# A change to a kernel

A Trainium2 kernel in raw Bass. Each change is traced through the code before it is run; then its result is given, and at the end why.

## The inputs

From the reference program:

~~~python
D_MODEL = 1024
BATCH = 1
SEQ = 256
DEPTH = 2
HEAD_DIM = 64
RET_DIM = D_MODEL // 4
RET_HEADS = RET_DIM // HEAD_DIM
RET_CHUNK = 128
SSD_DIM = D_MODEL // 2
SSD_HEADS = SSD_DIM // HEAD_DIM
SSD_GROUPS = 2
SSD_STATE = 64
SSD_CONV = 4
SSD_CHUNK = 128
SSD_CONV_DIM = SSD_DIM + 2 * SSD_GROUPS * SSD_STATE
SWA_DIM = D_MODEL // 4
SWA_HEADS = SWA_DIM // HEAD_DIM
SWA_KV_HEADS = 2
SWA_KV_DIM = SWA_KV_HEADS * HEAD_DIM
WINDOW = 128
REL_BUCKETS = 32
REL_MAX_DIST = WINDOW
MIX_DIM = RET_DIM + SSD_DIM + SWA_DIM
IN_SIZES = (RET_DIM, RET_DIM, RET_DIM, RET_DIM,
            SSD_DIM, SSD_CONV_DIM, SSD_HEADS,
            SWA_DIM, SWA_KV_DIM, SWA_KV_DIM)
IN_DIM = sum(IN_SIZES)
D_FF = 2816
N_EXPERTS = 8
TOP_K = 2
D_FF_EXPERT = 3584
N_DENSE = (DEPTH + 1) // 2
N_MOE = DEPTH // 2
DEEPNORM_ALPHA = (2 * DEPTH) ** 0.25
DEEPNORM_BETA = (8 * DEPTH) ** -0.25
LN_EPS = 1e-5
CHUNK = 64
N_MEM = 256
MLSTM_HEADS = 4
MLSTM_WIDTH = D_MODEL
QKV_BLOCK = 4
MLSTM_CONV = 4
def setup_inputs(seed=0):
    out = dict(first_inputs(seed))
    for name, value in second_inputs(seed + 1).items():
        if name != "x":
            out[name + "_2"] = value
    return out
def setup_inputs(seed=0):
    import zlib
    import numpy as np
    out = dict(_drawn_inputs(seed))
    spreads = {}
    factors = {'conv_b': 3.517,
     'ssd_norm_w': 2.783,
     'sinks': 7.304,
     'router_b': 4.965,
     'ml_conv_b_2': 3.308,
     'ml_norm_g_2': 6.043,
     'ml_skip_2': 8.0,
     'cv_ln_g_2': 4.883,
     'cv_ln_b_2': 5.718,
     'cv_b_pw_2': 3.518,
     'norm_x_2': 8.0,
     'norm_mem_2': 8.0,
     'norm_ffn_2': 2.706,
     'ffn_b_up_2': 2.691,
     'ffn_dw_b_2': 2.776,
     'final_norm_2': 2.786}
    for name, (base, spread) in spreads.items():
        noise = np.random.default_rng([zlib.crc32(name.encode()), seed]).standard_normal(out[name].shape)
        drawn = base * np.exp(spread * noise) if base else spread * noise
        out[name] = __import__('jax').numpy.asarray(drawn.astype(out[name].dtype))
    for name, factor in factors.items():
        out[name] = (out[name] * factor).astype(out[name].dtype)
    return out
~~~

## The kernel

This version passes the check below. Parts that the changes do not touch are left out, as marked.

~~~python
import math
import numpy as np
import concourse.bass as bass
from concourse import mybir
from contextlib import ExitStack
F32 = mybir.dt.float32
F32R = mybir.dt.float32r
I32 = mybir.dt.int32
ACT = mybir.ActivationFunctionType
ALU = mybir.AluOpType
AX = mybir.AxisListType.X
AP = bass.AP
D = 1024
S = 256
# ... lines 15 to 80 left out
N_PAIRS = 11
def downs(p):
    if p < N_PAIRS - 2:
        return (p - 1,) if p else ()
    return {N_PAIRS - 2: (), N_PAIRS - 1: (N_PAIRS - 3,), N_PAIRS: (N_PAIRS - 2, N_PAIRS - 1)}[p]
def u_ffn(wg, wu, wd, up0, key):
    out = []
    for p in range(N_PAIRS + 1):
        if p < N_PAIRS:
# ... lines 90 to 104 left out
def stream_plan(A):
    out = []
    for l in range(2):
# ... lines 108 to 113 left out
        if l == 0:
            out += u_ffn(A["ffn_w_gate"][0], A["ffn_w_up"][0], A["ffn_w_down"][0], 0, "ffn")
# ... lines 116 to 161 left out
def emit_program(nc, ctx, A, out):
# ... lines 163 to 181 left out
    PS = ctx.enter_context(nc.psum_tensor("PS", [128, 8, 512], F32))
# ... lines 183 to 231 left out
    pe_res, act_res, dve_res = sig("pe_res"), sig("act_res"), sig("dve_res")
    act_ffn, dve_ffn = sig("act_ffn"), sig("dve_ffn")
# ... lines 234 to 280 left out
    ring, slot_of, before, held = [0, 1], [], [], {}
# ... lines 282 to 323 left out
    def split_hi(a):
        n = cursor["hi"]
        cursor["hi"] += 1
        if n < len(halved):
            i = halved[n]
            a.wait_ge(*raw[slot_of[i]](i))
            if n >= NH:
                a.wait_ge(*used(halved[n - NH]))
            a.activation(HI[:, n % NH, 0:size(i)], raw_at(i), ACT.Copy).then_inc(*hi.up(i))
    def split_lo(v):
        m = cursor["lo"]
        cursor["lo"] += 1
        if m < len(halved):
            i = halved[m]
            n = size(i)
            v.wait_ge(*hi(i))
            v.tensor_tensor(LO[:, m % NH, 0:n], raw_at(i), HI[:, m % NH, 0:n].bitcast(F32), ALU.subtract).then_inc(
                *lo.up(i))
# ... lines 342 to 425 left out
    def turn(t, parts):
        for d, s_ in parts:
# ... lines 428 to 637 left out
            o += n
        for tile, dst, src in row_dmas:
            if tile:
                a.dma_start(dst, src).then_inc(*par.up())
        a.wait_ge(*dve_front("ones"))
        a.dma_start(relb[0:32, :], A["rel_bias"]).then_inc(*hot.up())
        a.dma_start(HOT[0:33, :], A["cst"][0:33, C_HOT:C_N]).then_inc(*hot.up())
        a.wait_ge(*pe_front("param", 0))
        a.activation(PC[:, 0:128], PS[:, 0, 0:128], ACT.Copy).then_inc(*act_front.up("param", 0))
        a.wait_ge(*pe_front("small"))
        a.activation(posf, PS[:, 2, 128:130], ACT.Copy)
        a.activation(view(dtb, [1, 80]), PS[:, 2, 0:80], ACT.Copy).then_inc(*act_front.up("small"))
        a.wait_ge(*act_front.last())
        a.activation(alog, alog, ACT.Exp).then_inc(*act_front.up("alog"))
        a.wait_ge(*pe_front("param", 1))
        a.activation(PC[:, 128:late_at], PS[:, 1, 0:late_at - 128], ACT.Copy).then_inc(*act_front.up("param", 1))
        for h in range(4):
            a.wait_ge(*pe_front("bias", h))
            a.activation(RB[:, h, :], PS[:, 4 + h % 3, 0:384], ACT.Copy).then_inc(*act_front.up("bias", h))
        split_hi(a)
        split_hi(a)
    def act_rotary(a):
        a.wait_ge(*pool_mix("angle"))
        a.activation(SIN, ang, ACT.Sin).then_inc(*act_front.up("sin"))
        a.activation(COS, ang, ACT.Sin, scale=0.5).then_inc(*act_front.up("cos"))
    def act_bias_out(a):
        a.wait_ge(*act_front("bias", 3))
        a.dma_start(scr[:].rearrange("h p n -> p h n"), RB).then_inc(*bias_out.up())
    def act_bias_in(a):
        a.wait_ge(*bias_out.all())
        scr0 = scr[0, 0:1, 0:1]
        for h in range(4):
            a.dma_start(BT[:, h, :], AP(scr0.tensor, h * 128 * 384 + 127, [[383, 128], [1, 256]])).then_inc(*bias_in.up())
    def pool_rotary(g):
        g.wait_ge(*act_front("small"))
        g.wait_ge(*cst0.all())
        for k in range(2):
            z = g.tensor_scalar(ang[:, k, :], CST[:, C_INV:C_INV + 32], posf[:, k:k + 1], None, ALU.mult)
        z.then_inc(*pool_mix.up())
        g.wait_ge(*pool_mix.last())
        magic = 12582912.0
        g.tensor_scalar(kk, ang, 1.0 / (2 * math.pi), magic, ALU.mult, ALU.add).then_inc(*pool_mix.up())
        g.wait_ge(*pool_mix.last())
        g.tensor_scalar(kk, kk, magic, None, ALU.subtract).then_inc(*pool_mix.up())
        c1 = 6.28125
        c2 = float((np.array([2 * math.pi - c1], np.float32).view(np.uint32) & np.uint32(0xFFFFF000)).view(np.float32)[0])
        for cc in (c1, c2, 2 * math.pi - c1 - c2):
            g.wait_ge(*pool_mix.last())
            g.tensor_scalar(turns, kk, cc, None, ALU.mult).then_inc(*pool_mix.up())
            g.wait_ge(*pool_mix.last())
            g.tensor_tensor(ang, ang, turns, ALU.subtract).then_inc(*pool_mix.up())
        g.wait_ge(*pool_mix.last())
        g.tensor_scalar(ang, ang, math.pi, -math.pi, ALU.min, ALU.max).then_inc(*pool_mix.up("angle"))
    def dve_front_program(v):
        v.memset(ONER, 1.0)
        v.memset(relb[0:64, :], 1.0).then_inc(*dve_front.up("ones"))
        for m in range(8):
            ada_step(v, m)
            if m == 1:
                v.wait_ge(*small.all())
                v.tensor_copy(POSF, POSI).then_inc(*dve_front.up("posrow"))
        split_lo(v)
        dve_ada_first(v, 6)
        split_lo(v)
    def dve_cosine(v):
        v.wait_ge(*act_front("cos"))
        v.tensor_tensor(COS, COS, COS, ALU.mult).then_inc(*dve_front.up())
        v.wait_ge(*dve_front.last())
        v.tensor_scalar(COS, COS, -2.0, 1.0, ALU.mult, ALU.add).then_inc(*dve_front.up("rotary"))
    def act_late_params(a, n):
        if n == 0:
            a.wait_ge(*dve_fm(("f", 0), "lo", 3))
            a.dma_start(WR[:, :, :], A["router_w"][0].rearrange("(c p) n -> p c n", p=128)).then_inc(*misc.up())
        for dst, src in late_dmas[n::7]:
            a.dma_start(dst, src).then_inc(*par_late.up())
    def pe_late_params(t, g):
        if g == 0:
            t.wait_ge(*par_late.all())
        if g == 2:
            t.wait_ge(*act_front("late", 0))
# ... lines 718 to 725 stand in the diff
    DG = ar(5120, 8, 128)
    def dve_diag(v, tag, cols):
        for c in range(8):
            z = v.tensor_scalar(DG[:, c, :], ident, cols[:, c:c + 1], None, ALU.mult)
        z.then_inc(*dve_res.up("diag", tag))
    def pe_rows(t, tag):
        t.wait_ge(*dve_res("diag", tag))
        for h in range(2):
            for c in range(4):
                z = t.matmul(PS[:, h, 128 * c:128 * c + 128], ones, DG[:, 4 * h + c, :], start=True, stop=True)
            z.then_inc(*pe_res.up("rows", tag, h))
    def act_rows(a, tag, dst):
        for h in range(2):
            a.wait_ge(*pe_res("rows", tag, h))
            a.activation(dst[:, 512 * h:512 * h + 512], PS[:, h, :], ACT.Copy).then_inc(*act_res.up("rows", tag, h))
    LNR = ar(2048, 2, 1024)
    GB = ar(4096, 1024)
    TT = ar(0, 2, 1024)
    def sp_gains(s, l, j):
        for q, nm in enumerate(("ln_g", "ln_b")):
            s.dma_start((LG2, LB2)[q] if l + j == 2 else LNR[:, q, :], AP(A[nm].tensor, A[nm].offset + (2 * l + j) * D, [[0, 128], [1, D]])).then_inc(
                *gains.up(l, j, q))
    def act_residual(a, l, j):
        act_rows(a, (l, j), GB)
    def dve_residual(v, l, j, key, between):
        v.wait_ge(*act_res("rows", (l, j), 1))
        for k in range(2):
            for nb in range(2):
                ns, q = slice(512 * nb, 512 * nb + 512), 2 * k + nb
                v.wait_ge(*bank_done(key, q))
                v.tensor_tensor(TT[:, k, ns], PS[:, 4 + q, :], GB[:, ns], ALU.mult).then_inc(*dve_res.up())
                v.wait_ge(*dve_res.last())
                v.scalar_tensor_tensor(X[:, k, ns], X[:, k, ns], ALPHA, TT[:, k, ns], ALU.mult, ALU.add).then_inc(
                    *dve_res.up())
                v.wait_ge(*dve_res.last())
                v.bn_stats(STT[:, k, 6 * nb:6 * nb + 6], X[:, k, ns]).then_inc(*dve_res.up())
            v.wait_ge(*dve_res.last())
            v.bn_aggr(MV[:, k, :], STT[:, k, 0:12]).then_inc(*dve_res.up("var", l, j, k))
        between()
        for k in range(2):
            v.wait_ge(*pool_rs("res", l, j, k))
            for nb in range(2):
                xs = X[:, k, 512 * nb:512 * nb + 512]
                z = v.tensor_scalar(xs, xs, MV[:, k, 0:1], RS[:, k:k + 1], ALU.subtract, ALU.mult)
                z.then_inc(*(dve_res.up("z", l, j, nb) if k else dve_res.up()))
    def dve_gains(v, l, j, k):
        v.wait_ge(*dve_res("z", l, j, 1))
        v.wait_ge(*gains(l, j, 1))
        v.tensor_tensor(X[:, k, :], X[:, k, :], LNR[:, 0, :], ALU.mult).then_inc(*dve_res.up())
        v.wait_ge(*dve_res.last())
        v.tensor_tensor(X[:, k, :], X[:, k, :], LNR[:, 1, :], ALU.add).then_inc(*dve_res.up("x", l, j, k))
    def dve_combine(v, l, j):
        nl, sc, sh = ((0, 32, 24), (1, 8, 0), (1, 32, 24))[2 * l + j]
        v.tensor_tensor(HSC, pcols(f"ln_g{l}{j}", 8), MOD[:, nl, sc:sc + 8], ALU.mult)
        v.tensor_tensor(HSH, pcols(f"ln_b{l}{j}", 8), MOD[:, nl, sc:sc + 8], ALU.mult).then_inc(*dve_res.up())
        v.wait_ge(*dve_res.last())
        v.tensor_tensor(HSH, HSH, MOD[:, nl, sh:sh + 8], ALU.add).then_inc(*dve_res.up("combined", l, j))
    R = ar(6144, 2, 1024)
    SZ = ar(8192, 2, 512)
    XP = ar(9216, 6, 259)
    XC1 = ar(10770, 6, 256)
    QK = ar(12306, 4, 256)
    AVD = ar(13330, 2, 136)
    XS = ar(13602, 2, 512)
    XD = ar(14626, 2, 512)
    QT1 = ar(15650, 4, 256)
    FV, FDT = ar(15650, 256), ar(15906, 256)
    E8 = ar(0, 8, 384)
    RT = ar(3072, 4, 384)
    LG = ar(4608, 4, 384)
    PT1 = ar(9216, 4, 384)
    O8, O8s = ar(15650, 8, 64), ar(16162, 8, 64)
    m8, v8 = SMT[:, 0:8], SMT[:, 8:16]
    DTt, AA, T8, U8, CS, CSN = [SMT[:, 16 + 16 * i:32 + 16 * i] for i in range(6)]
    m4 = SMT[:, 112:116]
    mx, ng, den, ek = [SMT[:, 128 + 8 * i:136 + 8 * i] for i in range(4)]
    def halves(a):
        return a.rearrange("p (t h) -> p t h", t=2)
    def pe_mixer1(t, l):
        if l == 0:
# ... lines 806 to 969 left out
    def act_mixer1(a, l):
# ... lines 971 to 1076 left out
        act_residual(a, l, 0)
# ... lines 1078 to 1088 left out
    def dve_mixer1(v, l):
# ... lines 1090 to 1210 left out
        ada()
        split_lo(v)
        ada()
        v.wait_ge(*act_mix("xs", l, 3))
        v.tensor_tensor(XD.rearrange("p t (h d) -> p t h d", h=8), XS.rearrange("p t (h d) -> p t h d", h=8),
                        view(DTt, [8, 2], [1, 8], [0, 64]), ALU.mult).then_inc(*dve_mix.up("xd", l))
        v.wait_ge(*act_mix("probs", l))
        v.wait_ge(*act_mix("ek", l))
        v.tensor_tensor(den, den, ek, ALU.add).then_inc(*dve_mix.up())
        v.wait_ge(*dve_mix.last())
        v.reciprocal(den, den).then_inc(*dve_mix.up("den", l))
        decay(4)
        decay(5)
        ret_decay(0)
        ret_decay(1)
        ada()
        split_lo(v)
        ada()
        decay(6)
        decay(7)
        ret_decay(2)
        ret_decay(3)
        ada()
        split_lo(v)
        h8 = lambda a: a.rearrange("p t (h d) -> p t h d", h=8)
        v.wait_ge(*dve_mix("xd", l))
        v.tensor_tensor(h8(XS), h8(XS), view(dsk[:, l, :], [0, 2], [1, 8], [0, 64]), ALU.mult).then_inc(*dve_mix.up("skip", l))
        gate(0)
        gate(1)
        ada()
        v.wait_ge(*pe_mix("inner", l))
        po = PS[:, 6, :].rearrange("p (a b) -> p a b", a=8)
        v.tensor_reduce(m8, po, AX, ALU.add).then_inc(*dve_mix.up())
        v.wait_ge(*dve_mix.last())
        v.tensor_scalar(m8, m8, 1.0 / 64, None, ALU.mult).then_inc(*dve_mix.up())
        v.wait_ge(*dve_mix.last())
        v.tensor_tensor(O8, po, every8(m8), ALU.subtract).then_inc(*dve_mix.up())
        v.wait_ge(*dve_mix.last())
        v.tensor_tensor(O8s, O8, O8, ALU.mult).then_inc(*dve_mix.up())
        v.wait_ge(*dve_mix.last())
        v.tensor_reduce(v8, O8s, AX, ALU.add).then_inc(*dve_mix.up())
        v.wait_ge(*dve_mix.last())
        v.tensor_scalar(v8, v8, 1.0 / 64, None, ALU.mult).then_inc(*dve_mix.up("retvar", l))
        v.wait_ge(*act_mix("rg", l))
        v.wait_ge(*pe_mix("pv", l))
        v.wait_ge(*dve_mix("den", l))
        R4 = R[:, :, 768:1024].rearrange("p t (h d) -> p t h d", h=4)
        v.wait_ge(*pool_rs("ret", l))
        v.tensor_tensor(O8, O8, every8(v8), ALU.mult).then_inc(*dve_mix.up())
        v.wait_ge(*dve_mix.last())
        v.tensor_tensor(R[:, :, 0:256], R[:, :, 768:1024], O8.rearrange("p (t h) d -> p t (h d)", t=2),
                        ALU.mult).then_inc(*dve_mix.up("retout", l))
        v.wait_ge(*dve_mix.last())
        v.tensor_tensor(R4, PS[:, 7, :].rearrange("p (t h d) -> p t h d", t=2, h=4), view(den, [4, 2], [1, 4], [0, 64]),
                        ALU.mult).then_inc(*dve_mix.up("swa", l))
        dve_diag(v, (l, 0), MOD[:, l, 16:24])
        v.wait_ge(*dve_mix("skip", l))
        for k in range(2):
            v.wait_ge(*pe_mix("y", l, k))
            v.tensor_tensor(XS[:, k, :], PS[:, 4 + k, :], XS[:, k, :], ALU.add).then_inc(*dve_mix.up())
            v.wait_ge(*act_ev(f"in{l}r2", k))
            v.wait_ge(*dve_mix.last())
            v.tensor_tensor(XS[:, k, :], XS[:, k, :], SZ[:, k, :], ALU.mult).then_inc(*dve_mix.up("gated", l, k))
        split_lo(v)
        ada()
        v.wait_ge(*pool_rs("ssd", l))
        v.tensor_tensor(R[:, :, 256:768].rearrange("p t (g d) -> p t g d", g=2),
                        XS.rearrange("p t (g d) -> p t g d", g=2), view(m4, [2, 2], [1, 2], [0, 256]),
                        ALU.mult).then_inc(*dve_mix.up("ssd", l))
        dve_fm_scaled(v, ("mix", l), [2, 3, 0, 1], X2H, X2L, lambda c: pcol(f"ssd_norm{l}", c - 2) if 2 <= c < 6 else None,
                      MIXED)
        if l == 1:
            dve_combine(v, 1, 0)
            v.wait_ge(*dve_res("combined", 1, 0))
            dve_diag(v, "scale", HSC)
        split_lo(v)
        if l == 1:
            v.wait_ge(*pe_res("rows", "scale", 1))
            dve_diag(v, "shift", HSH)
        split_lo(v)
# ... lines 1291 to 1303 stand in the diff
    HF = ar(7168, 2, 512)
    PD = ar(4096, 2, 4, 258)
    CV = ar(6160, 2, 4, 256)
    def pe_ffn(t, key, tag, free_g, free_u, done, before_end, paired=False):
        n = 0
        for p in range(N_PAIRS + 1):
            if p < N_PAIRS:
                for half, nm in ((0, "g"), (1, "u")):
                    i, b = CH[key + nm][p], (p % 2) * 2 + half
                    t.wait_ge(*lo(i))
                    if p > 1:
                        t.wait_ge(*(free_u(p - 2) if half else free_g(p - 2)))
                    if p + half == 0:
                        for q in range(4):
                            t.wait_ge(*dve_fm(tag, "lo", q))
                            mm_fm(t, i, b, X1H, X1L, 0, (2 * q, 2 * q + 1))
                    else:
                        mm_fm(t, i, b, X1H, X1L, 0, range(8))
                    mm_fm(t, i, b, X1H, X1L, 1, range(8)).then_inc(*used.up(i))
                    done(n, p)
                    n += 1
            if p == N_PAIRS and paired:
                before_end()
                pair = CH[key + "d"][N_PAIRS - 2:]
                for q, i in zip(downs(p), pair):
                    t.wait_ge(*lo(i))
                    t.wait_ge(*dve_ffn(key, "lo", q))
                mm_down_pair(t, pair, lambda n, c: RH3[:, (N_PAIRS - 2 + n) % 3, c, :],
                             lambda n, c: RL3[:, (N_PAIRS - 2 + n) % 3, c, :], [4, 5, 6, 7], key + "d").then_inc(
                    *used.up(pair[1]))
            for q in downs(p) if p < N_PAIRS or not paired else ():
                i = CH[key + "d"][q]
                t.wait_ge(*lo(i))
                t.wait_ge(*dve_ffn(key, "lo", q))
                if q == N_PAIRS - 1:
                    before_end()
                mm_down(t, i, lambda c: RH3[:, q % 3, c, :], lambda c: RL3[:, q % 3, c, :], [4, 5, 6, 7], q == 0,
                        q == N_PAIRS - 1, key + "d").then_inc(*used.up(i))
                done(n, p)
                n += 1
    def act_hidden(a, key, p, src):
        a.wait_ge(*dve_ffn(key, "hid", p))
        if p > 2:
            a.wait_ge(*used(CH[key + "d"][p - 3]))
        a.activation(RH3[:, p % 3].rearrange("p c n -> p (c n)"), src, ACT.Copy).then_inc(*act_ffn.up(key, "hi", p))
    def dve_hidden(v, key, p, src):
        v.wait_ge(*act_ffn(key, "hi", p))
        v.tensor_tensor(RL3[:, p % 3].rearrange("p c n -> p (c n)"), src,
                        RH3[:, p % 3].rearrange("p c n -> p (c n)").bitcast(F32), ALU.subtract).then_inc(
            *dve_ffn.up(key, "lo", p))
    def ada_of(n):
        return ADA1 + n - (n > 8) - (n > 17) - (n > 26)
    MEM, MSQ, MT = ar(8192, 2, 1024), ar(10240, 2, 1024), ar(13602, 8, 256)
    MEM_BANKS = (0, 1, 3, 2)
    mem_cols = nc.dram_tensor("scr_mem", [128, 2048], F32)
    def sp_memory(s):
        s.wait_ge(*dve_ada("step", len(ADA) - 1))
        for k in range(2):
            s.dma_start(MEM[:, k, :], A["mem_2"][0, 128 * k:128 * k + 128, :]).then_inc(*mem_in.up(k))
    def act_memory_squares(a):
        act_squares(a, MEM, lambda k, ns: MSQ[:, k, ns], lambda q: mem_in(1), "mem")
    def dve_memory(v):
        v.wait_ge(*pool_rs("rms", "mem"))
        dve_scale(v, MEM, MEM, RSM, "mem")
    def pe_memory(t):
        t.wait_ge(*dve_two("normed", 1, "mem"))
        t.wait_ge(*act_res("rows", (0, 1), 1))
        for cp in range(4):
            if cp > 1:
                t.wait_ge(*act_front("late", (1, 2)[cp - 2]))
            turn(t, [(PS[:, MEM_BANKS[cp], 256 * ci + 128 * tt:256 * ci + 128 * tt + 128],
                      MEM[:, tt, 128 * (2 * cp + ci):128 * (2 * cp + ci) + 128])
                     for ci in range(2) for tt in range(2)]).then_inc(*pe_fm.up("mem", cp))
    def act_memory(a):
        for cp in range(4):
            a.wait_ge(*pe_fm("mem", cp))
            a.activation(MT[:, 2 * cp:2 * cp + 2, :], PS[:, MEM_BANKS[cp], :].rearrange("p (c n) -> p c n", c=2),
                         ACT.Copy).then_inc(*act_fm.up("mem", cp))
        a.wait_ge(*act_fm("mem", 3))
        a.dma_start(mem_cols[:], MT.rearrange("p c n -> p (c n)")).then_inc(*mem_out.up())
    def sp_memory_cols(s, l):
        s.wait_ge(*mem_out.all())
        s.wait_ge(*pe_two("scores", 3, l))
        s.dma_start(MF.rearrange("p c n -> p (c n)"), mem_cols[:]).then_inc(*mf_in.up(l))
    def act_memory_cols(a, l):
        a.wait_ge(*mf_in(l))
        for c in range(8):
            z = a.activation(MF[:, c, :], MF[:, c, :], ACT.Copy, scale=pcol(f"norm_mem{l}", c))
        z.then_inc(*act_two.up("memory", l))
    def pe_ffn1(t):
        def done(n, p):
            if n in (9, 18, 28):
                t.wait_ge(*dve_ffn("ffn", "hid", p - 1))
                pe_ada_sum(t, 2 + n // 9, 2 * ((p + 1) % 2))
        def before_end():
            t.wait_ge(*dve_ada("mod", 5))
            pe_late_params(t, 0)
            pe_late_params(t, 1)
            pe_rows(t, (0, 1))
        pe_to_fm(t, ("f", 0), X, [2, 3], lambda nb: dve_res("z", 0, 0, nb))
        pe_ffn(t, "ffn", ("f", 0), lambda p: act_ffn("ffn", "silu", p) if p not in (2, 5) else dve_ada("mod", 3 + p // 3),
               lambda p: dve_ffn("ffn", "hid", p), done, before_end, True)
    def act_ffn1(a):
        a.wait_ge(*dve_res("combined", 0, 0))
        act_fm_biased(a, ("f", 0), [2, 3], ACT.Identity, lambda c: HSC[:, c:c + 1], lambda c: HSH[:, c:c + 1])
# ... lines 1409 to 1415 stand in the diff
            a.activation(SG[:, p % 2, :], PS[:, (p % 2) * 2, :], ACT.Silu).then_inc(*act_ffn.up("ffn", "silu", p))
            act_hidden(a, "ffn", p, HF[:, p % 2, :])
            if 3 <= p < 10:
# ... lines 1419 to 1429 stand in the diff
            if n in (10, 19):
                dve_ada_sum(v, 2 + n // 9, 2 * ((p + 1) % 2))
            split_lo(v)
            if n < 27 and n not in (8, 17, 26):
                ada_step(v, ada_of(n))
        def hidden(p):
            v.wait_ge(*act_ffn("ffn", "silu", p))
            v.wait_ge(*used(CH["ffnu"][p]))
            v.tensor_tensor(HF[:, p % 2, :], SG[:, p % 2, :], PS[:, (p % 2) * 2 + 1, :], ALU.mult).then_inc(
                *dve_ffn.up("ffn", "hid", p))
            dve_hidden(v, "ffn", p, HF[:, p % 2, :])
        dve_fm_biased(v, ("f", 0), X1H, X1L)
        split_lo(v)
        done(0, 0)
        done(1, 0)
        hidden(0)
        for p in range(1, N_PAIRS - 1):
            done(3 * p - 1, p)
            done(3 * p, p)
            hidden(p)
            if p < N_PAIRS - 2:
                done(3 * p + 1, p)
# ... lines 1452 to 1466 stand in the diff
    PP, PG, PGT = ar(8448, 2, 2, 128), ar(8960, 2, 2, 128), ar(9472, 2, 256)
    SGm, HFm = ar(9984, 2, 512), ar(11008, 2, 512)
    YE = ar(12032, 2, 1024)
    GB2, LG2, LB2 = ar(14080, 1024), ar(15104, 1024), CST[:, C_DEC:C_DEC + 1024]
    CMP, CM2 = ar(9984, 2, 8, 8), ar(10112, 2, 8, 8)
    SCR, SHR = ar(12032, 1024), ar(13056, 1024)
    GH = X1H[:, :, :].rearrange("p a b -> p (a b)").rearrange("p (s c n) -> p s c n", s=2, c=8)
    GL = X1L[:, :, :].rearrange("p a b -> p (a b)").rearrange("p (s c n) -> p s c n", s=2, c=8)
    RHm = X2H[:, :, :].rearrange("p a b -> p (a b)").rearrange("p (s c n) -> p s c n", s=4, c=4)
    RLm = X2L[:, :, :].rearrange("p a b -> p (a b)").rearrange("p (s c n) -> p s c n", s=4, c=4)
    def pe_router(t):
        t.wait_ge(*act_res("rows", "gate", 1))
        for cp in range(4):
            if cp % 2 == 0:
                t.wait_ge(*dve_res("z", 1, 0, cp // 2))
            turn(t, [(PS[:, cp, 256 * ci + 128 * tt:256 * ci + 128 * tt + 128],
                      X[:, tt, 128 * (2 * cp + ci):128 * (2 * cp + ci) + 128])
                     for ci in range(2) for tt in range(2)]).then_inc(*pe_moe.up("xf", cp))
        t.wait_ge(*act_moe("xf", 3))
        t.wait_ge(*misc.all())
        for k in range(2):
            for c in range(8):
                z = t.matmul(PS[:, 0, 8 * k:8 * k + 8], XF[:, c, 128 * k:128 * k + 128], WR[:, c, :], start=(c == 0),
                             stop=(c == 7))
        z.then_inc(*pe_moe.up("logits"))
        t.wait_ge(*dve_moe("picked"))
        t.matmul(PS[:, 1, 0:8], tri, RK[:, 0, :], start=True, stop=True)
        t.matmul(PS[:, 1, 8:16], ones, RK[:, 0, :], start=True, stop=False)
        t.matmul(PS[:, 1, 8:16], tri, RK[:, 1, :], start=False, stop=True)
        t.matmul(PS[:, 1, 16:24], ones, RK[:, 0, :], start=True, stop=False)
        t.matmul(PS[:, 1, 16:24], ones, RK[:, 1, :], start=False, stop=True).then_inc(*pe_moe.up("ranked"))
    def act_router(a):
        a.wait_ge(*dve_res("combined", 1, 0))
        for cp in range(4):
            a.wait_ge(*pe_moe("xf", cp))
            for ci in range(2):
                c = 2 * cp + ci
                z = a.activation(XF[:, c, :], PS[:, cp, 256 * ci:256 * ci + 256], ACT.Identity, bias=HSH[:, c:c + 1],
                                 scale=HSC[:, c:c + 1])
            z.then_inc(*act_moe.up("xf", cp))
        a.wait_ge(*dve_moe("shifted"))
        a.activation(GG, GG, ACT.Exp).then_inc(*act_moe.up("exp"))
    def dve_router(v):
        v.wait_ge(*act_res("rows", "shift", 1))
        v.wait_ge(*dve_res("z", 1, 0, 1))
        for k in range(2):
            z = v.tensor_tensor(HM[:, k, :], X[:, k, :], SCR, ALU.mult)
        z.then_inc(*dve_moe.up())
        v.wait_ge(*dve_moe.last())
        for k in range(2):
            z = v.tensor_tensor(HM[:, k, :], HM[:, k, :], SHR, ALU.add)
        z.then_inc(*dve_moe.up("hm"))
        for cp in (1, 3):
            v.wait_ge(*pe_moe("xf", cp))
        dve_gains(v, 1, 0, 0)
        v.wait_ge(*pe_moe("logits"))
        v.tensor_tensor(LGT, PS[:, 0, 0:16].rearrange("p (k n) -> p k n", k=2), view(rbias, [0, 2], [1, 8]),
                        ALU.add).then_inc(*dve_moe.up())
        v.wait_ge(*dve_moe.last())
        mine, other = view(LGT, [8, 2], [1, 8], [0, 8]), view(LGT, [8, 2], [0, 8], [1, 8])
        low = view(CST[:, C_LOW:C_LOW + 64], [0, 2], [8, 8], [1, 8])
        v.tensor_tensor(CMP, other, mine, ALU.is_gt)
        v.tensor_tensor(CM2, other, mine, ALU.is_equal).then_inc(*dve_moe.up())
        v.wait_ge(*dve_moe.last())
        v.tensor_tensor(CM2, CM2, low, ALU.mult).then_inc(*dve_moe.up())
        v.wait_ge(*dve_moe.last())
        v.tensor_tensor(CMP, CMP, CM2, ALU.add).then_inc(*dve_moe.up())
        v.wait_ge(*dve_moe.last())
        v.tensor_reduce(RK, CMP, AX, ALU.add).then_inc(*dve_moe.up())
        v.wait_ge(*dve_moe.last())
        v.tensor_scalar(RK, RK, 1.5, None, ALU.is_lt).then_inc(*dve_moe.up("picked"))
        v.tensor_reduce(m1, LGT, AX, ALU.max).then_inc(*dve_moe.up())
        v.wait_ge(*dve_moe.last())
        v.tensor_tensor(GG, LGT, view(m1, [1, 2], [0, 8]), ALU.subtract).then_inc(*dve_moe.up("shifted"))
        dve_gains(v, 1, 0, 1)
        v.wait_ge(*act_moe("exp"))
        v.tensor_tensor(GG, GG, RK, ALU.mult).then_inc(*dve_moe.up())
        v.wait_ge(*dve_moe.last())
        v.tensor_reduce(den2, GG, AX, ALU.add).then_inc(*dve_moe.up())
        v.wait_ge(*dve_moe.last())
# ... lines 1547 to 1639 left out
    def pe_moe_program(t):
# ... lines 1641 to 1644 left out
        for n in range(7 * NEXP + 1):
            x, b = n // 7, n % 7
            for q, nm in ((0, "g"), (1, "u")) if x < NEXP else ():
                bk = 2 * q + n % 2
                for k in range(2):
# ... lines 1650 to 1653 left out
                    if k == 0 and n > 1:
                        t.wait_ge(*(dve_moe("hid", n - 2) if q else act_moe("silu", n - 2)))
# ... lines 1656 to 1683 left out
    def pe_turn_hidden(t, n):
        t.wait_ge(*dve_moe("hid", n))
        if n > 0:
            t.wait_ge(*dve_moe("hidlo", n - 1))
        turn(t, [(PS[:, 4, 128 * j:128 * j + 128], HFm[:, n % 2, 128 * j:128 * j + 128]) for j in range(4)]).then_inc(
            *pe_moe.up("hid", n))
    def act_hidden_moe(a, n):
        a.wait_ge(*pe_moe("hid", n))
        if n > 2:
            a.wait_ge(*used(CH[f"moe{(n - 3) // 7}d"][2 * ((n - 3) % 7) + 1]))
        a.activation(RHm[:, n % 3], PS[:, 4, :].rearrange("p (c n) -> p c n", c=4), ACT.Copy).then_inc(
            *act_moe.up("hid", n))
    def dve_hidden_moe(v, n):
        v.wait_ge(*act_moe("hid", n))
        v.tensor_tensor(RLm[:, n % 3], PS[:, 4, :].rearrange("p (c n) -> p c n", c=4), RHm[:, n % 3].bitcast(F32),
                        ALU.subtract).then_inc(*dve_moe.up("hidlo", n))
    def act_moe_program(a):
# ... lines 1701 to 1705 left out
        for n in range(7 * NEXP + 1):
# ... lines 1707 to 1711 left out
            if x < NEXP:
                split_hi(a)
                a.wait_ge(*used(CH[f"moe{x}g"][2 * b + 1]))
                if n > 1:
                    a.wait_ge(*dve_moe("hid", n - 2))
# ... lines 1717 to 1724 left out
    def dve_moe_program(v):
# ... lines 1726 to 1733 left out
        for n in range(7 * NEXP + 1):
# ... lines 1735 to 1739 left out
            if x < NEXP:
# ... lines 1741 to 1746 left out
                if n > 1:
                    v.wait_ge(*pe_moe("hid", n - 2))
                v.tensor_tensor(HFm[:, n % 2, :], SGm[:, n % 2, :], PS[:, 2 + n % 2, :], ALU.mult).then_inc(
                    *dve_moe.up("hid", n))
# ... lines 1751 to 1814 left out
    def pe_rest_body(t):
        t.wait_ge(*dve_moe("y", 7))
        i = 0
        for x in range(NEXP):
# ... lines 1819 to 1828 left out
            for b_ in range(7):
                if b_ > 0:
                    t.wait_ge(*dve_rest("hid", x, b_ - 1))
# ... lines 1832 to 1839 left out
                t.wait_ge(*dve_rest("hid", x, b_))
                turn(t, [(PS[:, 3, 128 * j:128 * j + 128], H1[:, 128 * j:128 * j + 128]) for j in range(4)]).then_inc(
                    *pe_rest.up("hid", x, b_))
                t.wait_ge(*act_rest("hid", x, b_))
# ... lines 1844 to 1860 left out
    def act_rest_body(a):
        a.wait_ge(*dve_moe("y", 7))
        for x in range(NEXP):
# ... lines 1864 to 1869 left out
            for b_ in range(7):
                a.wait_ge(*pe_rest("chunk", 42 * x + 6 * b_ + 3))
                a.activation(H1, PS[:, 0, :], ACT.Silu).then_inc(*act_rest.up("silu", x, b_))
                a.wait_ge(*pe_rest("hid", x, b_))
                a.activation(HT2, PS[:, 3, :].rearrange("p (c n) -> p c n", c=4), ACT.Copy).then_inc(
                    *act_rest.up("hid", x, b_))
# ... lines 1876 to 1880 left out
    def dve_rest_body(v):
        for x in range(NEXP):
# ... lines 1883 to 1886 left out
            for b_ in range(7):
                v.wait_ge(*act_rest("silu", x, b_))
                v.tensor_tensor(H1, H1, PS[:, 1, :], ALU.mult).then_inc(*dve_rest.up("hid", x, b_))
# ... lines 1890 to 1964 left out
    def pe_layer2(t, l):
# ... lines 1966 to 2169 left out
        pe_to_fm(t, ("nf", l), XN, [4, 5, 6, 7], lambda nb: dve_two("normed", nb, "ffn", l))
# ... lines 2171 to 2175 left out
    def act_layer2(a, l):
# ... lines 2177 to 2339 left out
        act_squares(a, X, xn, lambda q: dve_two("attx", q, l), "ffn", l)
# ... lines 2341 to 2344 left out
        for p in range(N_PAIRS):
            for q, nm in ((0, "g"), (1, "u")):
                a.wait_ge(*used(CH[key + nm][p]))
                if p > 1:
                    a.wait_ge(*dve_ffn(key, "conv", p - 2, q))
# ... lines 2350 to 2354 left out
                if q == 0:
                    a.wait_ge(*dve_ffn(key, "conv", p, 0))
# ... lines 2357 to 2359 left out
            if 0 < p < N_PAIRS - 2:
# ... lines 2361 to 2363 left out
    def dve_layer2(v, l):
# ... lines 2365 to 2601 left out
        dve_rms(v, X, XN, "ffn", l)
# ... lines 2603 to 2606 left out
        for p in range(N_PAIRS):
            for q in range(2):
                v.wait_ge(*act_ffn(key, "pad", p, q))
                for ci in range(2):
                    c = 22 * q + 2 * p + ci
                    s_, dst = PD[:, p % 2, 2 * q + ci, :], CV[:, p % 2, 2 * q + ci, :]
                    v.tensor_scalar(dst, s_[:, 0:256], pcol(f"ffn_dw_w{l}", c), pcol(f"ffn_dw_b{l}", c), ALU.mult,
                                    ALU.add).then_inc(*dve_ffn.up())
                    v.wait_ge(*dve_ffn.last())
                    v.scalar_tensor_tensor(dst, s_[:, 1:257], pcol(f"ffn_dw_w{l}", 44 + c), dst, ALU.mult,
                                           ALU.add).then_inc(*dve_ffn.up())
                    v.wait_ge(*dve_ffn.last())
                    z = v.scalar_tensor_tensor(dst, s_[:, 2:258], pcol(f"ffn_dw_w{l}", 88 + c), dst, ALU.mult, ALU.add)
                z.then_inc(*dve_ffn.up(key, "conv", p, q))
# ... lines 2621 to 2623 left out
            v.wait_ge(*dve_ffn(key, "conv", p, 1))
            v.wait_ge(*act_ffn(key, "silu", p))
            v.tensor_tensor(hv, hv, CV[:, p % 2, 0:2, :], ALU.mult).then_inc(*dve_ffn.up(key, "hid", p))
            dve_hidden(v, key, p, hv.rearrange("p c n -> p (c n)"))
            split_lo(v)
            if 0 < p < N_PAIRS - 2:
# ... lines 2630 to 2708 left out
    def gpsimd_program2(g):
        pool_last_norm(g)
        for l in range(2):
# ... lines 2712 to 2720 left out
            pool_rms(g, "ffn", l)
# ... lines 2722 to 2831 left out
~~~

## The check

Each version is built for the chip and then run in the instruction-level simulator with its race detector on. The run must end, and the outputs must be finite and agree with the reference within bounds. A version can fail by a data race, a semaphore race, a deadlock, NaN or inf, wrong values, a read of memory that it has not written, or a refusal by the build. The simulator fills memory that was never written with NaN and refuses most reads of bytes that still belong to an earlier tile.

## Change 1, to the kernel above

~~~diff
--- before.py
+++ after.py
@@ -718,8 +718,8 @@
         turn(t, [(PS[:, 2 + g % 2, 128 * (i - 4 * g):128 * (i - 4 * g) + r], PR2(i)[0:r, :])
                  for i in range(4 * g, min(4 * g + 4, 10)) for r in (min(128, late_n - 128 * i),)]).then_inc(
             *pe_front.up("late", g))
-    def act_late_columns(a):
-        for g in range(3):
+    def act_late_columns(a, parts):
+        for g in parts:
             o, n = late_at + 512 * g, min(512, late_n - 512 * g)
             a.wait_ge(*pe_front("late", g))
             a.activation(PC[:, o:o + n], PS[:, 2 + g % 2, 0:n], ACT.Copy).then_inc(*act_front.up("late", g))
@@ -1291,13 +1291,13 @@
         if l == 1:
             v.wait_ge(*pe_res("rows", "shift", 1))
             dve_diag(v, "gate", MOD[:, 1, 40:48])
-        split_lo(v)
         def last_sum():
             if l == 0:
                 dve_ada_sum(v, 2, 1)
                 v.wait_ge(*dve_ada("mod", 2))
                 dve_combine(v, 0, 0)
         dve_residual(v, l, 0, f"out{l}", last_sum)
+        split_lo(v)
     RH3 = X2H[:, :, :].rearrange("p a b -> p (a b)").rearrange("p (s c n) -> p s c n", s=4, c=2)
     RL3 = X2L[:, :, :].rearrange("p a b -> p (a b)").rearrange("p (s c n) -> p s c n", s=4, c=2)
     SG = ar(6144, 2, 512)
@@ -1409,7 +1409,8 @@
         split_hi(a)
         for p in range(N_PAIRS):
             split_hi(a)
-            split_hi(a)
+            if p < N_PAIRS - 1:
+                split_hi(a)
             a.wait_ge(*used(CH["ffng"][p]))
             if p > 1:
                 a.wait_ge(*dve_ffn("ffn", "hid", p - 2))
@@ -1419,11 +1420,13 @@
                 act_late_params(a, p - 3)
             if 0 < p < N_PAIRS - 2:
                 split_hi(a)
+        split_hi(a)
         act_memory_squares(a)
         split_hi(a)
+        act_residual(a, 0, 1)
+        act_late_columns(a, (0, 1))
         split_hi(a)
-        act_residual(a, 0, 1)
-        act_late_columns(a)
+        act_late_columns(a, (2,))
         act_memory(a)
     def dve_ffn1(v):
         def done(n, p):
@@ -1452,15 +1455,15 @@
             if p in (1, 2):
                 dve_gains(v, 0, 0, p - 1)
         split_lo(v)
-        split_lo(v)
-        hidden(N_PAIRS - 1)
         dve_ada_sum(v, 5, 2)
         dve_diag(v, (0, 1), MOD[:, 0, 40:48])
         dve_combine(v, 0, 1)
+        hidden(N_PAIRS - 1)
         split_lo(v)
         split_lo(v)
         dve_memory(v)
         dve_residual(v, 0, 1, "ffnd", lambda: None)
+        split_lo(v)
     HM = ar(6144, 2, 1024)
     RK, RP, RP2, GG, LGT = [ar(8192 + 16 * i, 2, 8) for i in range(5)]
     m1, den2, CNT = ar(8272, 2), ar(8274, 2), ar(8280, 8)
~~~

### Trace

1. The diff, in order.
 - `act_late_columns(a, parts)`: loops over given groups. It touches PC, banks 2 and 3, and `act_front("late", g)`.
 - `dve_mixer1`: the last `split_lo` moves behind `dve_residual(l, 0)`. It touches LO and `lo`.
 - `act_ffn1`, loop: the second `split_hi` of trip 10 is dropped and one is added after the loop.
 - `act_ffn1`, tail: one `split_hi` moves behind `act_residual(a, 0, 1)` and late groups 0, 1; group 2 follows it.
 - `dve_ffn1`: sum 5, `dve_diag` and `dve_combine` move ahead of `hidden(10)`, one `split_lo` moves ahead to behind `hidden(10)`, and one ends up behind `dve_residual`. It touches DG, HSC, HSH, MOD, HF, banks 1 and 2.

2. Split counts. ACT before: 1 + 22 + 8 + 2 = 33. After: 1 + 21 + 8 + 3 = 33. DVE through `hidden(9)`: 1 + 2 + 8·3 + 2 = 29, then four calls in either version: 33. The plan has 22 gate/up chunks and 11 down chunks, also 33. Totals agree.

3. Stream positions: g0=0, u0=1, for p=1..8 g=3p-1, u=3p, d(p-1)=3p+1; g9=26, u9=27, g10=28, u10=29, d8=30, d9=31, d10=32. Let a be the FFN chunks already split on entry. The mixer lines that fix a are left out. Before `hidden(10)` DVE has now made 30 calls, covering up to a+29; before the residual 32 calls, covering up to a+31.

4. Does the residual wait for a down chunk that DVE splits only afterwards? `bank_done("ffnd", q)` needs d10=32, so a must be at least 1. The extra `split_lo` before `done(0, 0)` and one split per `done` fit a lead of NH-1, at least 1 for a double buffer. With a=1, d10 is covered, and the last call handles position 33. That also fits the mixer move: the moved call would handle g0, not an output chunk. No cycle is shown.

5. ACT tail with a=1. The call after the loop makes position 31, the next makes 32, and `act_residual` waits for `pe_res("rows", (0, 1), h)`. PE issues rows in `before_end()` ahead of `lo(31)` and `lo(32)`, so rows do not depend on the later `split_hi`. Late groups 0 and 1 are issued by PE just before rows. Group 2 belongs to a later PE stage that waits for `late` 0, already given. The ACT order closes.

6. Sum 5 before `hidden(10)`. On PE, `done(28, 10)` waits for `dve_ffn("ffn", "hid", 9)` and writes bank 2·(11%2)=2. It needs no trip 10 hidden value, so DVE is not blocked in a circle. DG is words 5120 to 6143, SG starts at 6144 and HF at 7168, so the early diagonal overlaps neither. HSC and HSH were last read by ACT before silu 0, long before `hidden(9)`. The SBUF side closes.

7. PSUM side: what did the old position of `dve_diag` hold back? `pe_rows` begins `t.wait_ge(*dve_res("diag", tag))` and then writes `PS[:, h, ...]`, banks 0 and 1. Trip 10 uses `(p % 2) * 2 + half`: g10 in bank 0, u10 in bank 1. ACT's silu 10 reads `PS[:, 0, :]`; `hidden(10)` reads `PS[:, 1, :]` on DVE.

8. Which wait keeps rows behind those reads now? PE after u10: `lo(30)` and `dve_ffn(key, "lo", 8)` for d8, then `before_end()`: `dve_ada("mod", 5)`, `par_late.all()`, `dve_res("diag", (0, 1))`. With a=1, `lo(30)` is given by the 30th or an extra earlier call. `mod 5` and `diag` are both signalled before `hidden(10)`. The late DMAs are queued on ACT in trips 3 to 9, before silu 10. None implies `silu 10` or `hid 10`. Waits for `dve_ffn("ffn", "lo", 10)` stand after `before_end()`.

9. In the old order DVE reached `diag` after `hidden(10)` had waited for silu 10 and `dve_hidden` had waited for ACT's copy of its result, so both bank reads were finished. That cover is gone. PE can overwrite bank 0 while ACT reads g10, and bank 1 before DVE multiplies by u10. The Trainium skill's PSUM page says engines must be kept apart by semaphore per bank and quadrant; the chip does not arbitrate.

10. Weighing: split totals, SBUF reuse and ACT order hold. A lead of 0 would instead stall the residual on d10, but the printed pattern points against it. The unordered PE write against the trip 10 reads of banks 0 and 1 exists on every schedule with the lead of step 4. Expected first failure: a data race in PSUM, which could also spoil values.

Verdict before the run: it fails with a data race (chance of passing: 6 in 100).

### Result

The version failed with a data race.

~~~text
PsumBankConflict: PSUM bank conflict (core 0): PE WRITE(PS) and the earlier Activation READ(PS) both use PSUM bank 0, partitions 0-31, and nothing orders them: the earlier instruction is Activation instruction #201 and engine PE is only synchronized with Activation instructions through #200.
Prior Instruction I-1397 : ACT Activation wait:S[dve_ffn]>=17 out=[dt.float32@AR_set+6144:[[16680, 128], [1, 512]]] in=[dt.float32@PS_set:[[4096, 128], [1, 512]], 0, 1, 0] func=ActivationFunctionType.Silu  update:S[act_ffn]++1
Current Instruction I-7668 :  PE Matmult wait:S[dve_res]>=26 out=[dt.float32@PS_set:[[4096, 128], [1, 128]]] in=[dt.float32@AR_set+5120:[[16680, 128], [1, 128]], dt.float32@CST_set+160:[[2048, 128], [1, 128]]] start_tensor_calc=True stop_tensor_calc=True tile_size=(128, 128) tile_position=(0, 0) 
~~~

## Trying a fix

Steps 7 to 9 found this: Activation #201 is silu 10 reading bank 0, PE's `Matmult` behind `dve_res` >= 26 the first rows product. `before_end` must wait for `hid` 10, which covers both banks' reads (DVE waits for `silu` 10 first) and keeps the early diagonal.

~~~diff
--- before.py
+++ after.py
@@ -1400,4 +1400,5 @@
             pe_late_params(t, 0)
             pe_late_params(t, 1)
+            t.wait_ge(*dve_ffn("ffn", "hid", N_PAIRS - 1))
             pe_rows(t, (0, 1))
         pe_to_fm(t, ("f", 0), X, [2, 3], lambda nb: dve_res("z", 0, 0, nb))
~~~

The wait orders the rows products after silu 10's read of bank 0 and the multiply's read of bank 1. It adds no circle: `hidden(10)` needs silu 10, `used` of u10 and sum 5, all issued by PE before `before_end`. Late groups 0 and 1 use banks 2 and 3, whose readers ended by `hid` 9 and `mod` 5. The remaining risk is the moved split calls, whose lead rests on left-out lines, layer 1 included. Chance of passing: 87 in 100.

The patched version passed the check.

The run confirms the patch in the simulator; the patched version was not run on a chip. It cures the fault and keeps every hunk, giving up only the overlap of the rows products with trip 10's reads. The wait could also stand earlier in `before_end`, at the price of holding the late groups too. The forecast's "all issued by PE" is wrong for silu 10, which ACT issues; the pass shows that the wait closes no circle all the same.

## Why change 1 failed

The deciding rule is in the Trainium skill's PSUM page: two engines on one bank and quadrant need a semaphore. Before the change, `diag` came after DVE's trip 10 product, so waiting for it also told PE that both banks had been read.

On a chip an overlap raises `PSUM_COLLISION`, and even without one an early write would replace g10 or u10. Whether timing lets that happen was not run.

The trace in hindsight. The verdict before the run was right, and steps 7 to 9 decided it. Recounted: 33 splits before and after on ACT, 29 on DVE through `hidden(9)`, and d10 at position 32, which DVE's 32nd call covers when a=1. Steps 4, 5 and 8 took the lead a=1 from a pattern, since the mixer lines that fix it are left out. The patched version keeps the change's split order and passed, so the doubts about a stall on d10 and about the moved splits are settled for the simulator. The message names only bank 0; the bank 1 race that step 9 also named follows from the same missing order, and the repair covers both.

To carry over. When a producer's signal is moved ahead of other work on its engine, list what the consumer learned only from the old position.
